# A change to a kernel

A Trainium2 kernel in Tile. Each change is traced through the code before it is run; then its result is given, and at the end why.

## The inputs

From the reference program:

~~~python
D_MODEL = 1024
BATCH = 1
SEQ = 256
DEPTH = 2
GRID_W = 64
CTX_LEN = 256
A_HEADS = 8
A_KV_HEADS = 2
A_HEAD_DIM = 64
A_WINDOW = 128
A_BLOCK = 128
ROPE_BASE = 10000.0
B_HEADS = 4
B_DK = 128
B_DV = 128
C_HEADS = 4
C_DK = 96
C_DV = 192
C_GATE_RANK = 16
C_GATE_TAU = 16.0
D_GROUPS = 4
D_GROUP_DIM = 64
CHUNK = 64
N_EXPERTS = 16
N_GROUPS = 4
E_PER_GROUP = N_EXPERTS // N_GROUPS
TOP_K = 2
D_FF = 512
N_EVEN = (DEPTH + 1) // 2
N_ODD = DEPTH // 2
A_Q = A_HEADS * A_HEAD_DIM
A_KV = A_KV_HEADS * A_HEAD_DIM
B_KW = B_HEADS * B_DK
B_VW = B_HEADS * B_DV
C_KW = C_HEADS * C_DK
C_VW = C_HEADS * C_DV
D_W = D_GROUPS * D_GROUP_DIM
IN_EVEN = A_Q + 2 * A_KV + 3 * B_KW + 2 * B_VW
MIX_EVEN = A_Q + B_VW
IN_ODD = 2 * C_KW + 2 * C_VW + 2 * C_GATE_RANK + D_W
MIX_ODD = C_VW + D_W
DEEPNORM_ALPHA = (2 * DEPTH) ** 0.25
DEEPNORM_BETA = (8 * DEPTH) ** -0.25
LN_EPS = 1e-5
NEG = -1e30
kernel_name = "hybrid_dit_swa_hgrn2_gla_fnet_moe"
_drawn_inputs = setup_inputs
def setup_inputs(seed: int = 0) -> dict:
    key = jax.random.key(seed)
    ks = jax.random.split(key, 24)
    f32 = jnp.float32
    D = D_MODEL
    def nrm(k, shape, scale):
        return jax.random.normal(k, shape, f32) * scale
    return {
        'x': nrm(ks[0], (BATCH, SEQ, D), 1.0),
        'c': nrm(ks[1], (BATCH, D), 1.0),
        'ctx': nrm(ks[2], (BATCH, CTX_LEN, D), 1.0),
        'c_ctx': nrm(ks[3], (D,), 1.0),
        'w_ada': nrm(ks[4], (DEPTH, D, 6 * D), 0.5 * D ** -0.5),
        'b_ada': nrm(ks[5], (DEPTH, 6 * D), 0.02),
        'ln_g': 1.0 + nrm(ks[6], (DEPTH, 2, D), 0.02),
        'ln_b': nrm(ks[7], (DEPTH, 2, D), 0.02),
        'w_in_even': nrm(ks[8], (N_EVEN, D, IN_EVEN), D ** -0.5),
        'attn_sink': nrm(ks[9], (N_EVEN, A_HEADS), 0.5),
        'hgrn_lb_logits': nrm(ks[10], (2, N_EVEN + 1, B_KW), 0.5),
        'hgrn_norm': 1.0 + nrm(ks[11], (N_EVEN, B_VW), 0.02),
        'w_out_even': nrm(ks[12], (N_EVEN, MIX_EVEN, D), DEEPNORM_BETA * MIX_EVEN ** -0.5),
        'w_in_odd': nrm(ks[13], (N_ODD, D, IN_ODD), D ** -0.5),
        'gla_gate_w': nrm(ks[14], (N_ODD, 2, C_GATE_RANK, C_KW), C_GATE_RANK ** -0.5),
        'gla_gate_b': nrm(ks[15], (N_ODD, 2, C_KW), 0.5),
        'gla_norm': 1.0 + nrm(ks[16], (N_ODD, C_VW), 0.02),
        'w_out_odd': nrm(ks[17], (N_ODD, MIX_ODD, D), DEEPNORM_BETA * MIX_ODD ** -0.5),
        'w_router': nrm(ks[18], (D, N_EXPERTS), D ** -0.5),
        'b_router': nrm(ks[19], (N_EXPERTS,), 0.01),
        'w_expert_gate': nrm(ks[20], (DEPTH, N_EXPERTS, D, D_FF), D ** -0.5),
        'w_expert_up': nrm(ks[21], (DEPTH, N_EXPERTS, D, D_FF), D ** -0.5),
        'w_expert_down': nrm(ks[22], (DEPTH, N_EXPERTS, D_FF, D), DEEPNORM_BETA * D_FF ** -0.5),
    }
def setup_inputs(seed=0):
    import zlib
    import numpy as np
    out = dict(_drawn_inputs(seed))
    spreads = {}
    factors = {'ctx': 3.476,
     'c_ctx': 2.684,
     'b_ada': 2.959,
     'attn_sink': 8.0,
     'hgrn_lb_logits': 3.048,
     'hgrn_norm': 33.391,
     'gla_gate_w': 5.016,
     'gla_gate_b': 3.971,
     'gla_norm': 45.571}
    for name, (base, spread) in spreads.items():
        noise = np.random.default_rng([zlib.crc32(name.encode()), seed]).standard_normal(out[name].shape)
        drawn = base * np.exp(spread * noise) if base else spread * noise
        out[name] = __import__('jax').numpy.asarray(drawn.astype(out[name].dtype))
    for name, factor in factors.items():
        out[name] = (out[name] * factor).astype(out[name].dtype)
    return out
~~~

## The kernel

This version passes the check below. Parts that the changes do not touch are left out, as marked.

~~~python
from contextlib import ExitStack, contextmanager
import numpy as np
import concourse.bass as bass
import concourse.tile as tile
from concourse import mybir
from concourse._compat import with_exitstack
FP = mybir.dt.float32
FR = mybir.dt.float32r
BF = mybir.dt.bfloat16
I32 = mybir.dt.int32
AF = mybir.ActivationFunctionType
OP = mybir.AluOpType
# ... lines 13 to 15 left out
D = 1024
# ... lines 17 to 20 left out
NW = 3
NX = 9
NR = 2 + NX + NW
NE_ = 4
DEPTH = 3
SEQ = [4 * (i % 4) + i // 4 for i in range(NE)]
def _consts():
# ... lines 28 to 30 left out
    def add(name, a):
# ... lines 32 to 37 left out
        parts.append(b)
# ... lines 39 to 66 left out
    same = (a // 64) == (b // 64)
# ... lines 68 to 105 left out
def hybrid_dit_kernel(ctx: ExitStack, tc: tile.TileContext, *aps, dbg=None, stop=99):
# ... lines 107 to 115 left out
    def pool(stack, name, bufs=1, side="left"):
        return stack.enter_context(tc.tile_pool(name=name, bufs=bufs, side=side, reuse_waits="tile"))
    cp = ctx.enter_context(tc.tile_pool(name="cp", bufs=1))
    wp = ctx.enter_context(tc.tile_pool(name="wp", bufs=NW))
    small = ctx.enter_context(tc.tile_pool(name="small", bufs=2))
    adap = ctx.enter_context(tc.tile_pool(name="adap", bufs=2))
    rp = ctx.enter_context(tc.tile_pool(name="rp", bufs=1, side="right", reuse_waits="tile"))
# ... lines 123 to 169 left out
    def load_w(src, k, n, pool=wp):
# ... lines 171 to 193 left out
    def norm_cols(lr):
# ... lines 195 to 198 left out
        yield
# ... lines 200 to 202 left out
        yield
    bz = cp.tile([128, 512], FP, name="bz")
    nc.gpsimd.memset(bz, 0.0)
    def ada_load(l, j, ring=None):
        src = w_ada[l][:, j * 512:(j + 1) * 512]
        ws = []
        for q in range(2):
            w = ring.tile([128, 4, 512]) if ring else wp.tile([128, 4, 512], FP, name="w", tag="w")
            nc.sync.dma_start(w, src[q * 512:(q + 1) * 512, :].rearrange("(k p) n -> p k n", p=128))
            ws.append(w)
        return ws, (l, j)
    def ada_part(ld):
        ws = ld[0]
# ... lines 216 to 222 left out
    def ada_col(l, j, ld=None):
        sb = adap.tile([128, 512], FP, name="adas", tag="adas")
        nc.scalar.copy(sb, ada_part(ld or ada_load(l, j)))
        ps = trt()
        for f in range(4):
            nc.tensor.matmul(ps[:, 2 * f:2 * f + 2], sb[:, f * 128:(f + 1) * 128], C("sel2"), start=True, stop=True,
                             skip_group_check=True)
        o = cols[:, l, SLOT[j // 2], (j % 2) * 4:(j % 2) * 4 + 4, :]
        nc.vector.tensor_tensor(o, ps[:, 0:8].rearrange("p (f r) -> p f r", r=2),
                                bcol[:, l, j, :, None].to_broadcast([128, 4, 2]), op=OP.add)
    def ada_row(l, j, dsts, add1=0.0, col=False, ld=None, bz_=None):
        ld = ld or ada_load(l, j)
# ... lines 235 to 239 left out
        yield
# ... lines 241 to 288 left out
    def ln_stats_act(a, junk):
# ... lines 290 to 293 left out
        nc.vector.tensor_scalar(mv[:, 1:2], sm[:, 0:1], -1.0 / D, None, op0=OP.mult)
        nc.vector.tensor_scalar(mv[:, 0:1], sm[:, 0:1], 1.0 / D, None, op0=OP.mult)
        nc.scalar.activation(junk, a, AF.Square, bias=mv[:, 1:2], accum_out=sm[:, 1:2])
        rstd_act(rs, sm[:, 1:2], 1.0 / D)
# ... lines 298 to 349 left out
    def affine_rows(p, l, i):
        g = p.tile([128, D], FP, name=f"lng{l}{i}")
        b = p.tile([128, D], FP, name=f"lnb{l}{i}")
# ... lines 353 to 370 left out
        ws = p.tile(shp, FP, name="rw0", bufs=1)
# ... lines 372 to 476 left out
            V.tensor_tensor(jt, ge[:, :, 0:NU], ge[:, :, 1:NU + 1], op=OP.subtract)
            V.scalar_tensor_tensor(rk, rj, -64.0, rk, op0=OP.mult, op1=OP.add)
            V.tensor_tensor(R, C("iota")[:, None, :].to_broadcast([128, 2, 64]),
                            rk[:, :, None].to_broadcast([128, 2, 64]), op=OP.is_equal)
            last = n == NB - 1
            if last:
                ci = self.p.tile([1, 2, 16], I32, name="rci")
                for q, w_ in enumerate((32, 64)):
                    V.tensor_scalar(ci[:, q], ps[0:1, 16:32], float(w_ - 1), None, op0=OP.add)
                    V.tensor_scalar(self.cni[:, q], ci[:, q], 5 + q, None, op0=OP.logical_shift_right)
                V.tensor_reduce(self.cni[:, 2, 0:1], self.cni[:, 1], axis=AX.X, op=OP.max)
            if self.l:
                gates(g)
                f = g[:, :, None]
            else:
                f = C(f"tok{NB}").rearrange("p (i b) -> p i b", i=2)[:, :, b:b + 1]
            V.tensor_tensor(jt, jt, f.to_broadcast([128, 2, NU]), op=OP.mult)
            V.tensor_tensor(Cm, OH[:, :, :, None].to_broadcast([128, 2, 16, NU]),
                            jt[:, :, None, :].to_broadcast([128, 2, 16, NU]), op=OP.mult)
            if self.l:
                for j in range(NU):
                    for o in (0, 64):
                        for i in range(2):
                            nc.tensor.matmul(self.tps[o:o + 64, j * 16:j * 16 + 16], R[:, i], Cm[:, i, :, j],
                                             start=n == 0 and i == 0 and j == 0, stop=last and i == 1,
                                             skip_group_check=True, tile_position=(0, o))
                if last:
                    V.tensor_copy(self.gt, self.tps[:, 0:16 * NU].rearrange("p (u e) -> p u e", u=NU))
                return
            for o in range(2):
                for i in range(2):
                    nc.tensor.matmul(self.tps[o * 64:o * 64 + 64, 0:8 * NU], R[:, i],
                                     Cm[:, i].rearrange("p e j -> p (e j)")[:, o::2], start=n == 0 and i == 0,
                                     stop=last and i == 1, skip_group_check=True, tile_position=(0, o * 64))
            if last:
                V.tensor_scalar(self.io[:, 1], self.tps[:, 0:8 * NU], float(NONE), None, op0=OP.add)
                V.tensor_scalar(self.io[:, 0], self.io[:, 1], NONE | (self.NT - 1), None, op0=OP.bitwise_and)
            gates(self.pw[:, :, b])
    def chunk_att(at, kt, qq, nb, d):
        ap = mmt()
        av = ap.rearrange("p (b t) -> p b t", b=4)
        msk = C("ub" if d else "uf").bitcast(u32)
        rng = []
        for i in range(4):
            ps, c0 = i * 32, (i // 2) * 64
            if (i % 2 == 0) != (d == 1):
                rng.append((ps, c0, c0 + 64))
            else:
                rng.append((ps, ps, ps + 32))
        for b in range(nb):
            for ps, lo, hi in rng:
                nc.tensor.matmul(av[ps:ps + 32, b, lo:hi], kt[:, b, ps:ps + 32], qq[:, b, 1, lo:hi], start=True,
                                 stop=True, skip_group_check=True, tile_position=(0, ps))
        for ps, lo, hi in rng:
            nc.vector.copy_predicated(at[ps:ps + 32, :, lo:hi],
                                      msk[ps:ps + 32, None, lo:hi].to_broadcast([32, nb, hi - lo]),
                                      av[ps:ps + 32, 0:nb, lo:hi])
    ORDER = ([0, 1, 2, 3, 4, 5, 6, 7], [3, 2, 1, 0, 7, 6, 5, 4])
    def mixer0(s0, sr):
        win = w_in_even[0]
        sc2 = rp.tile([128, 2, D], FP, name="sc2", tag="m", bufs=2)
        sh2 = rp.tile([128, 2, D], FP, name="sh2", tag="m", bufs=2)
        mA = pool(s0, "mA")
        g1 = mA.tile([128, 2, D], FP, name="g1")
        sx = ExitStack()
        mC = pool(sx, "mC", side="right")
        hx = mC.tile([128, 8, 512], FP, name="hx")
        qT = mC.tile([128, 4, 512], FP, name="qT")
        sm = s0.enter_context(ExitStack())
        m0 = pool(sm, "m0")
        zx = m0.tile([128, 4, D], FP, name="zx")
        z = zx.rearrange("p (d c) (e n) -> p d (c e) n", d=2, e=2)
        hqT, hi = hx[:, 0:4], hx[:, 4:8]
        gate = m0.tile([128, 4, 512], FP, name="gate")
        kT2 = [m0.tile([128, 2, 512], FR, name=f"kT{i}") for i in range(2)]
        v = m0.tile([128, 4, 128], FP, name="v")
        mk = m0.tile([128, 2, 128], BF, name="mk")
        idb = m0.tile([128, 128], BF, name="idb")
        snk = m0.tile([128, 8], FP, name="snk")
        def fill0():
# ... lines 557 to 562 stand in the diff
            xn, xT = zx, hx
            m2 = pool(sa, "m2", 2)
            sq_ = sa.enter_context(ExitStack())
            mq = pool(sq_, "mq0")
            att_c[0] = mq.tile([128, n1 - n0], FP, name="att_c")
            nc.scalar.dma_start(xn[:, 2:4, :], x[0].rearrange("(b p) n -> p b n", p=128))
            lds = [ada_load(0, j) for j in (2, 0)]
            nc.scalar.dma_start(xn[:, 0:2, :], ctxin[0].rearrange("(b p) n -> p b n", p=128))
            lds += [ada_load(0, j) for j in (3, 1)]
            for n, b in enumerate((2, 3, 0, 1)):
                normalize(xn[:, b, :], xn[:, b, :])
                xn_transpose(xT, xn[:, b, :], b)
                if n < 2:
                    ada_col(*lds[n][1], lds[n])
            modulate_split(0, xT, up, range(4))
            for ld in lds[2:]:
                ada_col(*ld[1], ld)
            wt = split_w(m2, win[:, 512:768], 8, 256)
            nc.sync.dma_start(att_c[0], cst_d[:, n0:n1])
            modulate_split(0, xT, up, range(4, 8))
            if "uT0" in dbg:
                ud = m1.tile([128, 8, 512], FP, name="ud")
                nc.vector.tensor_tensor(ud, up[0].bitcast(FP), up[1].bitcast(FP), op=OP.add)
                dump("uT0", ud)
            if stop < 1:
                return None
            row_bcast(snk, attn_sink[0:1, :])
            def feat(wt, o, dst_fn):
                ps = mmt()
                mm3(ps, lambda i, k: wt[i][:, k, o:o + 128], lambda i, k: up[i][:, k, :], 8)
                dst_fn(ps)
            def toks(wt, n, o, dst_fn, bp):
                ps = mmt()
                for i2 in range(2):
                    b = bp * 2 + i2
                    mm3(ps[:, i2 * n:(i2 + 1) * n], lambda i, k: up[i][:, k, b * 128:(b + 1) * 128],
                        lambda i, k: wt[i][:, k, o:o + n], 8)
                dst_fn(ps[:, 0:2 * n].rearrange("p (b n) -> p b n", b=2), bp)
            def rope(t):
                ps = trt()
                nc.tensor.matmul(ps[:, 0:256], C("perm"), t, start=True, stop=True)
                r = mq.tile([128, 256], FP, name="rot", tag="rot")
                nc.vector.tensor_tensor(r, ps[:, 0:256], C("sin"), op=OP.mult)
                nc.vector.tensor_tensor(t, t, C("cos"), op=OP.mult)
                nc.vector.tensor_tensor(t, t, r, op=OP.add)
            def low_bound():
                lr = mz.tile([4, 512], FP, name="lr")
                nc.scalar.dma_start(lr, lbl.rearrange("d i n -> (d i) n"))
                yield
                lt = trt()
                for q in range(4):
                    nc.tensor.transpose(lt[:, q * 4:q * 4 + 4], lr[:, q * 128:(q + 1) * 128], ident[0:4, 0:4])
                lc = mz.tile([128, 4, 2, 2], FP, name="lc")
                nc.vector.tensor_copy(lc, lt[:, 0:16].rearrange("p (q d i) -> p q d i", q=4, d=2))
                lm = mz.tile([128, 4, 2], FP, name="lm")
                nc.vector.tensor_tensor(lm, lc[:, :, :, 0], lc[:, :, :, 1], op=OP.max)
                for i in range(2):
                    nc.vector.tensor_tensor(lc[:, :, :, i], lc[:, :, :, i], lm, op=OP.subtract)
                nc.scalar.activation(lc, lc, AF.Exp)
                nc.vector.tensor_tensor(lm, lc[:, :, :, 0], lc[:, :, :, 1], op=OP.add)
                nc.vector.reciprocal(lm, lm)
                nc.vector.tensor_tensor(lm, lm, lc[:, :, :, 0], op=OP.mult)
                yield
                for d in range(2):
                    lp = mmt()
                    for q in range(4):
                        nc.tensor.matmul(lp[:, q * 128:(q + 1) * 128], lm[:, q, d:d + 1].to_broadcast([128, 128]), ident,
                                         start=True, stop=True, skip_group_check=True)
                    nc.scalar.copy(lb[:, d, :], lp)
                yield
            fl = fill0()
            kT = qT[:, 3, :]
            feat(wt, 0, lambda ps: nc.scalar.copy(kT, ps))
            rope(kT[:, 256:512])
            for kv in range(2):
                for hf in range(2):
                    nc.scalar.copy(kT2[0][hf * 64:hf * 64 + 64, kv, :], kT[kv * 64:kv * 64 + 64, :])
                for hf in range(2):
                    ks = slice(kv * 64, kv * 64 + 64)
# ... lines 642 to 703 left out
        with ExitStack() as sb:
            m2 = pool(sb, "m4", 2)
            tc.keep_in_program_order(nc.scalar.preload_act_table_set("natural_log_exp_and_others"))
            def att_scores(b, kv, rsum):
                W = 256 if b < 2 else 512
# ... lines 709 to 720 left out
                for g in range(4):
                    hh = kv * 4 + g
                    sp = mmt()
                    for i in range(2):
                        nc.tensor.matmul(sp[:, 0:W], Q[:, g, :], kT2[i][:, kv, 0:W], start=i == 0,
# ... lines 726 to 730 left out
                    nc.vector.tensor_reduce(nm[:, g:g + 1], sp[:, 0:W], axis=AX.X, op=OP.max)
                    nc.vector.tensor_scalar(nm[:, g:g + 1], nm[:, g:g + 1], snk[:, hh:hh + 1], -1.0, op0=OP.max,
                                            op1=OP.mult)
                    nc.scalar.activation(P[:, g, 0:W], sp[:, 0:W], AF.Exp, bias=nm[:, g:g + 1],
# ... lines 735 to 740 left out
            def att_values(b, Ps, ops):
                nk = 2 if b < 2 else 4
                for kb in range(nk):
                    pts = []
                    for kv in range(2):
# ... lines 746 to 749 left out
                        pts.append(m2.tile([128, 512], FP, name="pts", tag="pts", bufs=3))
# ... lines 751 to 755 left out
            def attention():
                for b in (2, 3, 0, 1):
                    rsum = m2.tile([128, 4, 2], FP, name="rsum", tag="rsum")
                    Ps = []
                    for kv in range(2):
                        Ps.append(att_scores(b, kv, rsum[:, :, kv]))
                        yield
# ... lines 763 to 774 left out
                    yield
            def hgrn(hd):
                hc = slice(hd * 128, hd * 128 + 128)
                qh, ats, Ss = [], [], []
                for d in range(2):
# ... lines 780 to 817 left out
                    yield
                    at = m2.tile([128, 4, 128], FP, name="at", tag="at")
# ... lines 820 to 835 left out
                    qh.append(qq)
                    ats.append(at)
                    Ss.append(S)
                    if d:
                        nc.vector.tensor_tensor(at, at, ats[0], op=OP.add)
                    yield
# ... lines 842 to 866 left out
                yield
            def side():
                for n in range(4):
                    next(fl, None)
                    yield
                router_prep(0, 2, m2)
                for _ in attention():
                    yield
                for _ in fl:
                    yield
# ... lines 877 to 898 left out
        for n in range(4):
            w = wp.tile([128, 8, 256], FP, name="w", tag="w")
# ... lines 901 to 909 left out
            wos.append(wo)
# ... lines 911 to 914 left out
        hx, hc = (rh.tile([128, 2, D], FP, name=n, tag=n) for n in ("hx", "hc"))
# ... lines 916 to 920 left out
        u_d = dr.tile([512, D], FP, name="u_d0")
        hT = wp.tile([128, 2, 8, 128], FP, name="w", tag="w")
        ub = wp.tile([128, 2, D], FP, name="w", tag="w")
        junk = po.tile([128, D], BF, name="junk")
# ... lines 925 to 943 left out
    def mixer1(s0, sr, h, rh, hc, y_d, pw, g2s, pre, ring):
# ... lines 945 to 954 left out
        def cols_w(o, n, ws=None):
# ... lines 956 to 965 left out
        with ExitStack() as sa:
            m1 = pool(sa, "n1")
            lnr = [m1.tile([128, D], FP, name=f"lnr{i}") for i in range(2)]
            gnb = m1.tile([128, 768], FP, name="gnb1")
            def y_load(b):
                yk = rp.tile([128, 2, D], FP, name="yk", tag="m", bufs=2)
# ... lines 972 to 975 left out
            def block(b, yk):
# ... lines 977 to 981 left out
                yield
                nc.vector.tensor_tensor(y, y, g2s[r], op=OP.mult)
                nc.vector.scalar_tensor_tensor(hb, hb, ALPHA, y, op0=OP.mult, op1=OP.add)
                yield
                scale_shift(hb, hb, lnr[0], lnr[1], ln_stats(hb))
                yield
# ... lines 988 to 991 left out
                yield
                xT = m1.tile([128, 8, 128], FP, name="xT1", tag="xT1", bufs=2)
                for q in range(2):
# ... lines 995 to 1006 left out
                    yield
                split(up[0][:, :, bs], up[1][:, :, bs], xT)
                yield
            def blocks(ba, bb, skew):
                ga, gb = block(ba, y_load(ba)), block(bb, y_load(bb))
                for _ in range(skew):
                    next(ga)
                    yield
                for _ in ga:
                    next(gb)
                    yield
                for _ in gb:
                    yield
            wt = cols_w(1568, 256, pre)
            for i in range(2):
                nc.sync.dma_start(lnr[i], (ln_g, ln_b)[i][0, 1:2, :].to_broadcast([128, D]))
# ... lines 1023 to 1048 left out
        free = hc.rearrange("p b n -> p (b n)")
# ... lines 1050 to 1060 left out
        g12 = rp.tile([128, 2, D], FP, name="g2", tag="g2")
        g2, g1 = g12[:, 0], g12[:, 1]
        IT = 1.0 / 16
        def kvr_w(i):
            o = 296 * i
            wt = cols_w(384 + o, 296)
            for b in range(4):
                toks(wt, 296, b, lambda ps, b: (nc.scalar.copy if b % 2 else nc.vector.tensor_copy)(
                    kvr[:, b, o:o + 296], ps))
                yield
        def decays():
# ... lines 1072 to 1075 left out
            for d in range(2):
                for b in (2, 3, 0, 1):
# ... lines 1078 to 1084 left out
                    yield
        def z_cols():
            wt = cols_w(2336, 256)
            for b in (2, 3):
                toks(wt, 256, b, lambda ps, b: nc.vector.tensor_copy(zz[:, b - 2, :], ps))
                yield
        def fourier():
            dft = wp.tile([128, _DFT.shape[1]], FP, name="w", tag="w")
            nc.sync.dma_start(dft, dft_d)
            for fc in range(2):
# ... lines 1095 to 1104 left out
                yield
        def gla(hd):
# ... lines 1107 to 1114 left out
            for d in range(2):
# ... lines 1116 to 1139 left out
                yield
# ... lines 1141 to 1143 left out
                yield
# ... lines 1145 to 1148 left out
                for n in range(7):
# ... lines 1150 to 1162 left out
                    if n in (3, 6):
                        yield
                qh.append(qq)
                ats.append(at)
                Ss.append(S)
# ... lines 1168 to 1186 left out
            for b in range(2):
                nc.vector.scalar_tensor_tensor(og[:, b, vc], ops[:, b * 192:(b + 1) * 192], rr[:, b:b + 1],
                                               gate[:, b, vc], op0=OP.mult, op1=OP.mult)
            yield
        def weave(*gens):
            gens = list(gens)
            while gens:
                for g in list(gens):
                    if next(g, gens) is gens:
                        gens.remove(g)
        def both(*gens):
            for g in gens:
                yield from g
        def ada_g():
            for j, t in ((4, g1), (5, g1), (10, g2), (11, g2)):
                yield from ada_row(1, j, [("rowc", t)])
                yield
        def prep():
            router_prep(1, 1, m2)
            yield
        for _ in kvr_w(3):
            pass
        weave(both(kvr_w(0), kvr_w(1)), decays())
        weave(gla(0), gla(3), both(kvr_w(2), z_cols()))
        weave(gla(1), gla(2), both(fourier(), ada_g(), prep()))
        mix = [rp.tile([128, 8, 256], FR, name=f"mix1{i}", tag="m", bufs=2) for i in range(2)]
        for k in range(6):
            tp = trt()
            for b in range(2):
                nc.tensor.transpose(tp[:, b * 128:(b + 1) * 128], og[:, b, k * 128:(k + 1) * 128], ident)
            split(mix[0][:, k, :], mix[1][:, k, :], tp[:, 0:256])
        fm_ = fm.rearrange("p (c n) -> p c n", c=2)
        split(mix[0][:, 6:8, :], mix[1][:, 6:8, :], fm_)
        if "mixT1" in dbg:
            mx = m2.tile([128, 8, 256], FP, name="mx1", bufs=1)
            nc.vector.tensor_tensor(mx, mix[0].bitcast(FP), mix[1].bitcast(FP), op=OP.add)
            dump("mixT1", mx)
        sm.close()
        wr_ = pool(sr, "wr1", side="right")
        ring.slots += [lambda sh, dt: wr_.tile(sh, dt, name="wx", tag="w", bufs=NE_)] * NE_
        ring.load_more(NE_)
        po = pool(s0, "po1")
        wos = []
        for n in range(4):
            w = load_w(w_out_odd[0][:, n * 256:(n + 1) * 256], 8, 256)
            wo = [po.tile([128, 8, 256], FR, name=f"wo1{i}", tag=f"wo{i}", bufs=4) for i in range(2)]
            split(wo[0], wo[1], w)
            wos.append(wo)
        lnr = affine_rows(po, 1, 0)
        hT = wp.tile([128, 2, 8, 128], FP, name="w", tag="w")
        rt = Router(1, 2, pool(s0, "rt1", 2))
        def first(n, b):
            bs, hb = slice(n * 128, n * 128 + 128), h[b]
            out_proj(h, b, lambda i, k: mix[i][:, k, bs], wos, g1, po)
            h_transpose(hT[:, n], hb)
            rt.logits(n, 0, hT[:, n])
            st = ln_stats(hb, True)
            scale_shift(hb, hb, *lnr, st)
            t = rt.normed(n, 0, st)
            return n, b, hb, ln_stats(hb, True), t
        uh, ul = (p.tile([128, 2, D], FR, name=f"u{i}", tag=t) for i, (p, t) in enumerate(((rh, "hc"), (wr_, "ul"))))
        def second(n, b, hb, st, t):
            rt.choose(n, n, 0, st, t)
            nb = small.tile([128, 1], FP, name="nb", tag="nb")
            nc.vector.scalar_tensor_tensor(nb, st[0], -1.0, st[1], op0=OP.mult, op1=OP.mult)
            for i in range(2):
                cs = slice(i * 512, i * 512 + 512)
                u = po.tile([128, 512], FP, name="opt", tag="opt", bufs=2)
                nc.scalar.activation(u, hb[:, cs], AF.Identity, bias=nb, scale=st[1])
                split(uh[:, n, cs], ul[:, n, cs], u)
        for a in [first(n, b) for n, b in enumerate((2, 3))]:
            second(*a)
        return g2, g1, rt, uh, ul
    class Ring:
        def __init__(self, l):
            self.l, self.slots, self.n, self.loads, self.W = l, [], 0, [], {}
            self.todo = []
            for e, before in zip(SEQ + [None], [None] + SEQ):
                self.todo += [(e, i, q) for i in range(2) for q in range(2) if e is not None]
# ... lines 1266 to 1275 stand in the diff
        def load_more(self, n, after=None):
            for e, i, q in self.todo[:n]:
                src = (w_gate, w_up, w_down)[i][self.l, e]
                k, m = (4, 512) if i < 2 else (2, 1024)
                w = self.tile([128, k, m])
                ins = nc.sync.dma_start(w, src[q * k * 128:(q + 1) * k * 128, :].rearrange("(k p) n -> p k n", p=128))
                self.loads.append(ins)
                for a in [after] + self.loads[-1 - DEPTH:-DEPTH]:
                    if a is not None:
                        tc.add_manual_dep(ins.ins, a.ins.name,
                                          mybir.DependencyInfo(mybir.DependencyClass.Sync, mybir.DependencyReason.DATA),
                                          reason="a short queue of loads")
                self.W.setdefault(e, []).append(w)
            del self.todo[:n]
    def zeros(ps, zb):
        nc.tensor.matmul(ps, zb, zb[:, None, :].to_broadcast([128, ps.shape[1] // 128, 128]), start=True, stop=True)
    def mid(hs, hp):
        nc.scalar.activation(hs, hp[0:64, :], AF.Silu)
        nc.vector.tensor_tensor(hs, hs, hp[64:128, :], op=OP.mult)
    def hpose(p, tp, hs, tag, o=0):
        r = hs.shape[0]
        for k in range(4):
            nc.tensor.transpose(tp[:, k * r:(k + 1) * r], hs[:, k * 128:(k + 1) * 128], ident[o:o + r, o:o + r])
        hT = p.tile([128, 4, r], FP, name="hT", tag=tag, bufs=1)
        nc.vector.tensor_copy(hT, tp[:, 0:4 * r].rearrange("p (k t) -> p k t", k=4))
        return hT
    def up(hp, xT, ws):
        for k in range(8):
            for i in range(2):
                nc.tensor.matmul(hp[i * 64:i * 64 + 64, :], xT(k), ws[2 * i + k // 4][:, k % 4, :],
                                 start=k == 0, stop=k == 7, skip_group_check=True, tile_position=(0, i * 64))
    def down(yp, hT, ws):
        for k in range(4):
            for n in range(2):
                nc.tensor.matmul(yp[n * 64:n * 64 + 64, :], hT[:, k, :],
                                 ws[4 + k // 2][:, k % 2, n * 512:(n + 1) * 512],
                                 start=k == 0, stop=k == 3, skip_group_check=True, tile_position=(0, n * 64))
    POOL, PE, ACT, DVE = (mybir.EngineType.Pool, mybir.EngineType.PE, mybir.EngineType.Activation,
                          mybir.EngineType.DVE)
    def moe0(s0, u_d, rt, ring):
        NT, NU, cni, io = rt.NT, rt.NU, rt.cni, rt.io
# ... lines 1317 to 1324 stand in the diff
        y_d = dr.tile([2 * NT, D], FP, name="y_d")
        xg = [xp_.tile([128, D], FP, name=f"xg{i}") for i in range(3)]
# ... lines 1327 to 1333 stand in the diff
            nc.vector.memset(t, 0.0)
            nc.scalar.dma_start(t[0:2, :], b_ada[0:1, (10 + i) * 512:(11 + i) * 512].to_broadcast([2, 512]))
        for t in xg + [xo_, yo] + yss:
            nc.gpsimd.memset(t, 0.0)
        zb = xp_.tile([128, 128], BF, name="zb")
        nc.vector.memset(zb, 0.0)
        load_more(nx)
        turn = [0]
        def bank():
            turn[0] += 1
            return (trt if turn[0] % 2 else act)()
        def count(e, *engines):
            return nc.values_load(cni[0:1, 0, e:e + 1], engines=engines,
                                  skip_runtime_bounds_check_because="a count of at most NT tokens, for branches only")
        with ExitStack() as es:
            e2p = pool(es, "e4p0", 2)
            def gather(t, col):
                return nc.gpsimd.indirect_dma_start(out=t, out_offset=None, in_=u_d[:, :],
                                                    in_offset=bass.IndirectOffsetOnAxis(ap=col, axis=0),
                                                    bounds_check=NT - 1, oob_is_err=False)
            def scatter(ys, dcol):
                nc.gpsimd.indirect_dma_start(out=y_d[:, :],
                                             out_offset=bass.IndirectOffsetOnAxis(ap=dcol, axis=0),
                                             in_=ys, in_offset=None, bounds_check=2 * NT - 1, oob_is_err=False)
            def xpose(xt):
                xT = e2p.tile([128, 8, 128], FP, name="xT", tag="xT")
                for q in range(2):
                    xp = trt()
                    for k in range(4):
                        kk = q * 4 + k
                        nc.tensor.transpose(xp[:, k * 128:(k + 1) * 128], xt[:, kk * 128:(kk + 1) * 128], ident)
                    (nc.vector.tensor_copy if q else nc.scalar.copy)(xT[:, q * 4:q * 4 + 4, :],
                                                                    xp.rearrange("p (k t) -> p k t", k=4))
                return [xT[:, :, 0:64], xT[:, :, 64:128]]
            def chunks(xT):
                return lambda k: xT[:, k, :]
            def rows_out(ys, yp):
                for n in range(2):
                    ns, rs_ = slice(n * 512, n * 512 + 512), slice(n * 64, n * 64 + 64)
                    (nc.vector.tensor_copy if n else nc.scalar.copy)(ys[:, ns], yp[rs_, :])
            NP = NU // 2
            def gathers(n):
                e = SEQ[n]
                return gather(xg[n % 3], io[:, 0, e * NP:e * NP + 1])
            def gather3(n):
                e = SEQ[n]
                with tc.If(count(e, POOL) > 4):
                    gather(xo[n % 2], io[0:64, 0, e * NP + 1:e * NP + 2])
            def scatters(e, ys):
                scatter(ys, io[:, 1, e * NP:e * NP + 1])
                with tc.If(count(e, POOL) > 4):
                    scatter(yo[0:64, :], io[0:64, 1, e * NP + 1:e * NP + 2])
            def unit_up(m, ws):
                xp = act()
                xT2 = e2p.tile([128, 8, 64], FP, name="xT2", tag="xT2", bufs=1)
                for k in range(8):
                    nc.tensor.transpose(xp[:, k * 64:(k + 1) * 64], xo[m][:, k * 128:(k + 1) * 128],
                                        ident[m * 64:m * 64 + 64, m * 64:m * 64 + 64])
                nc.vector.tensor_copy(xT2, xp.rearrange("p (k t) -> p k t", k=8))
                hp2 = bank()
                up(hp2, chunks(xT2), ws)
                mid(hs2[m], hp2)
            def unit_down(m, ws):
                hT2 = hpose(e2p, bank(), hs2[m], "hT2", 64)
                yp2 = bank()
                down(yp2, hT2, ws)
                rows_out(yo[0:64, :], yp2)
            def first_up(n, xT, nu):
                ws = W[SEQ[n]]
                hp = [mmt() for _ in range(2)]
                hs = e2p.tile([128, 512], FP, name="hs", tag="hs", bufs=2)
                zeros(hp[1], zb)
                up(hp[0], chunks(xT[0]), ws)
                with tc.If(nu > 2):
                    up(hp[1], chunks(xT[1]), ws)
                    with tc.If(nu > 4):
                        unit_up(n % 2, ws)
                for j in range(2):
                    mid(hs[j * 64:j * 64 + 64, :], hp[j])
                return hs
            def then_down(n, hT, nu):
                e = SEQ[n]
                ws = W.pop(e)
                ys = yss[n % 2]
                yp = [mmt() for _ in range(2)]
                down(yp[0], hT[0], ws)
                rows_out(ys[0:64, :], yp[0])
                with tc.If(nu > 2):
                    down(yp[1], hT[1], ws)
                    rows_out(ys[64:128, :], yp[1])
                    with tc.If(nu > 4):
                        unit_down(n % 2, ws)
                scatters(e, ys)
                load_more(6)
            def large():
                with tc.If(nc.values_load(cni[0:1, 2, 0:1], min_val=1, max_val=NU) > 3):
# ... lines 1430 to 1438 stand in the diff
                                unit_up(0, ws)
                                unit_down(0, ws)
                                scatter(yo[0:64, :], dc[:, 1])
                            unit(1, slice(e * NP + 1, e * NP + 2))
                            with tc.If(nv > 4):
                                with tc.For_i(2, NP, 1) as jv:
# ... lines 1445 to 1451 stand in the diff
            for n in range(NE + 1):
                before = hs
                if n < NE:
                    if n + 2 < NE:
                        gathers(n + 2)
                    if n + 1 < NE:
                        gather3(n + 1)
                    nus[n] = count(SEQ[n], PE, ACT, DVE)
                    hs = first_up(n, xTs.pop(0), nus[n])
                if n:
                    hT = hpose(e2p, bank(), before, "hT")
                    hT = [hT[:, :, 0:64], hT[:, :, 64:128]]
                if n + 1 < NE:
                    xTs.append(xpose(xg[(n + 1) % 3]))
# ... lines 1466 to 1477 stand in the diff
            for ld in lds[2:]:
                ada_col(*ld[1], ld)
        return y_d, [g2[:, 0], g2[:, 1]], pre
    def moe1(s0, us, ul, rt, g2, ys, ring):
        NT, NU, cni, r1, gt = rt.NT, rt.NU, rt.cni, rt.r1, rt.gt
        NB = len(us)
        nx = NX + 1 - len(ring.slots)
        wx = pool(s0, "wx1")
        ring.slots += [lambda sh, dt: wx.tile(sh, dt, name="wx", tag="w", bufs=nx)] * nx
        ring.slots += [lambda sh, dt: rp.tile(sh, dt, name="wm", tag="m", bufs=2)] * 2
        ring.slots += [lambda sh, dt: wp.tile(sh, dt, name="w", tag="w")] * NW
        W, load_more = ring.W, ring.load_more
        ep = pool(s0, "e3p1")
        zb = ep.tile([128, 128], BF, name="zb")
        nc.vector.memset(zb, 0.0)
        io1 = ep.tile([128, 64], FP, name="io1")
        nc.vector.tensor_scalar(io1, C("iota"), 1.0, None, op0=OP.add)
        Y = ep.tile([128, 2, D], FR, name="Y")
        load_more(nx + 2 + NW)
        accs = [[mmt() for _ in range(2)] for _ in us]
        turn = [0]
        def bank():
            turn[0] += 1
            return (trt if turn[0] % 2 else act)()
        def select(sel, e0, step, j=0):
            r = r1[:, :, e0::step] if step else r1[:, :, e0:e0 + 1]
            shp = [128, NB, r.shape[2], 64]
            if j:
                for b in range(NB):
                    nc.vector.tensor_scalar(sel[:, b, 0], io1, float(64 * j), r1[:, b, e0:e0 + 1], op0=OP.add,
                                            op1=OP.is_equal)
            else:
                nc.vector.tensor_tensor(sel, io1[:, None, None, :].to_broadcast(shp), r[:, :, :, None].to_broadcast(shp),
                                        op=OP.is_equal)
        def columns(ps, k, sel):
            for b in range(NB):
                for i, u in enumerate((us[b], ul[b])):
                    nc.tensor.matmul(ps, u[:, k * 128:(k + 1) * 128], sel[:, b].rearrange("p e s -> p (e s)"),
                                     start=b == 0 and i == 0, stop=b == NB - 1 and i == 1, skip_group_check=True)
        with ExitStack() as es:
            e2p = pool(es, "e4p1")
            def half_group(sel, q):
                xT = e2p.tile([128, 4, 256], FP, name="xT", tag="xT", bufs=3)
                for c in range(2):
                    ps = bank()
                    for i in range(2):
                        columns(ps[:, i * 256:(i + 1) * 256], q * 4 + c * 2 + i, sel)
                    for i in range(2):
                        k = q * 4 + c * 2 + i
                        s1, s0_ = cols[:, 1, 3, k, 0:1], cols[:, 1, 2, k, 0:1]
                        o, src = xT[:, c * 2 + i, :], ps[:, i * 256:(i + 1) * 256]
                        if i:
                            nc.scalar.activation(o, src, AF.Identity, bias=s0_, scale=s1)
                        else:
                            nc.vector.tensor_scalar(o, src, s1, s0_, op0=OP.mult, op1=OP.add)
                return xT
            def seats(sel):
                ps = bank()
                wT = e2p.tile([128, 2, 256], FR, name="wT", tag="wT", bufs=2)
                for m in range(2):
                    for b in range(NB):
                        s = sel[:, b, 2 * m:2 * m + 2].rearrange("p e s -> p (e s)").bitcast(FP)
                        nc.tensor.transpose(ps[:, m * 256 + b * 128:m * 256 + (b + 1) * 128], s, ident)
                nc.vector.tensor_copy(wT, ps.rearrange("p (m t) -> p m t", m=2))
                return wT
            def group(g):
                sel = e2p.tile([128, NB, 4, 64], FR, name="sel", tag="sel")
                select(sel, g, 4)
                a = half_group(sel, 0)
                yield
                b = half_group(sel, 1)
                G[g] = a, b, seats(sel)
                yield
            def row_out(y, yp, e, j, n):
                rs_ = slice(n * 64, n * 64 + 64)
                nc.vector.scalar_tensor_tensor(y, yp[rs_, :], gt[rs_, j, e:e + 1], g2[rs_, n * 512:(n + 1) * 512],
                                               op0=OP.mult, op1=OP.mult)
            def parts(halves=(slice(0, D),)):
                for cs in halves:
                    split(Y[:, 0, cs], Y[:, 1, cs], ys[:, cs])
# ... lines 1558 to 1609 left out
            for n in range(NE + 1):
                if n < NE:
                    e = SEQ[n]
                    ws = W[e]
# ... lines 1614 to 1630 left out
                if n:
                    e = SEQ[n - 1]
                    ws = W.pop(e)
                    o = (n - 1) % 2 * 64
                    y = ys[o:o + 64, :]
# ... lines 1636 to 1649 left out
                    load_more(6)
            in_order(start, (PE, ACT, DVE))
            with tc.If(nc.values_load(cni[0:1, 2, 0:1], min_val=1, max_val=NU) > 2):
                for e in range(NE):
                    nv = nc.values_load(cni[0:1, 1, e:e + 1], min_val=0, max_val=NU)
                    with tc.If(nv > 2):
                        ring.todo.extend((e, i, q) for i in range(3) for q in range(2))
                        load_more(6)
                        ws = W.pop(e)
# ... lines 1659 to 1678 left out
    with ExitStack() as s0:
        ring = Ring(1)
        g2, g1, rt, uh, ul = mixer1(s0, sr, h, rh, hc, y_d, rt.pw, g2, pre, ring)
    with ExitStack() as s0:
        accs, last = moe1(s0, *([u[:, b, :] for b in range(2)] for u in (uh, ul)), rt, g2, g1, ring)
        lnr = ring.tile([128, 2, D])
        for i, eng in enumerate((nc.sync, nc.scalar)):
            eng.dma_start(lnr[:, i, :], (ln_g, ln_b)[i][1, 1:2, :].to_broadcast([128, D]))
# ... lines 1687 to 1694 left out
        m1, r1 = ln_stats_act(h1, pc.tile([128, D], BF, name="junk"))
# ... lines 1696 to 1708 left out
def kernel(**inputs):
# ... lines 1710 to 1714 left out
    for name, a in feed:
        arrays[f"in_{name}_dram"] = a
        args.append(nc.dram_tensor(f"in_{name}_dram", a.shape, mybir.dt.from_np(a.dtype), kind="ExternalInput").ap())
    args.append(nc.dram_tensor("out_0_dram", (1, 256, 1024), FP, kind="ExternalOutput").ap())
# ... lines 1719 to 1722 left out
~~~

## The check

Each version is built for the chip and then run in the instruction-level simulator with its race detector on. The run must end, and the outputs must be finite and agree with the reference within bounds. A version can fail by a data race, a semaphore race, a deadlock, NaN or inf, wrong values, a read of memory that it has not written, or a refusal by the build. The simulator fills memory that was never written with NaN and refuses most reads of bytes that still belong to an earlier tile. Tile gives a tile its slot at its first write; tiles of one tag take their slots in the order in which the code first writes them, while other ready work may be reordered; a deadlock over slots is found when the kernel is built.

## Change 1, to the kernel above

~~~diff
--- before.py
+++ after.py
@@ -557,6 +557,9 @@
             rc = ("rowc", "rowx")
             for j, t, add1 in ((4, g1, 0.0), (5, g1, 0.0), (6, sh2, 0.0), (7, sh2, 0.0), (8, sc2, 1.0), (9, sc2, 1.0)):
                 yield from ada_row(0, j, [(rc[r], t[:, r]) for r in range(2)], add1, j // 2 in SLOT)
+            for j in (6, 7, 8, 9):
+                ada_col(1, j)
+                yield
         with ExitStack() as sa:
             m1 = pool(sa, "m1")
             up = [m1.tile([128, 8, 512], FR, name=f"uT{i}") for i in range(2)]
@@ -1266,10 +1269,10 @@
                 self.todo += [(before, 2, q) for q in range(2) if before is not None]
         @contextmanager
         def others(self, n):
-            kept, self.slots, self.n = (self.slots, self.n), [self.slots[(self.n + i) % len(self.slots)]
+            kept, self.W, self.loads, self.slots, self.n = (self.W, self.loads, self.slots, self.n), {}, [], [self.slots[(self.n + i) % len(self.slots)]
                                                               for i in range(len(self.slots) - n)], 0
             yield
-            self.slots, self.n = kept
+            self.W, self.loads, self.slots, self.n = kept
         def tile(self, shape, dt=FP):
             self.n += 1
             return self.slots[(self.n - 1) % len(self.slots)](shape, dt)
@@ -1317,8 +1320,8 @@
         nx = NX - len(ring.slots)
         wx = pool(s0, "wx0")
         ring.slots += [lambda sh, dt: wx.tile(sh, dt, name="wx", tag="w", bufs=nx)] * nx
+        ring.slots += [lambda sh, dt: wp.tile(sh, dt, name="w", tag="w")] * NW
         ring.slots += [lambda sh, dt: rp.tile(sh, dt, name="wm", tag="m", bufs=2)] * 2
-        ring.slots += [lambda sh, dt: wp.tile(sh, dt, name="w", tag="w")] * NW
         W, load_more = ring.W, ring.load_more
         xp_ = pool(s0, "e3p0")
         yo = xp_.tile([128, D], FP, name="yo")
@@ -1327,7 +1330,8 @@
         xo_ = xp_.tile([128, D], FP, name="xo")
         xo = [xo_[0:64, :], xo_[64:128, :]]
         hs2 = [yo[64:128, i * 512:(i + 1) * 512] for i in range(2)]
-        yss = [xp_.tile([128, D], FP, name=f"ys{i}") for i in range(2)]
+        yst = xp_.tile([128, 2, D], FP, name="ys")
+        yss = [yst[:, 0], yst[:, 1]]
         dc = xp_.tile([64, 2, 1], I32, name="dc")
         bzs = [xp_.tile([128, 512], FP, name=f"bz{i}") for i in range(2)]
         for i, t in enumerate(bzs):
@@ -1430,9 +1434,9 @@
                     for e in range(NE):
                         nv = nc.values_load(cni[0:1, 1, e:e + 1], min_val=0, max_val=NU)
                         with tc.If(nv > 3):
-                            ring.todo.extend((e, i, q) for i in range(3) for q in range(2))
+                            ring.todo[:0] = [(e, i, q) for i in range(3) for q in range(2)]
                             load_more(6)
-                            ws = W.pop(e)
+                            ws = ring.W.pop(e)
                             def unit(o, col):
                                 nc.vector.tensor_copy(dc, io[o * 64:o * 64 + 64, :, col])
                                 gather(xo[0], dc[:, 0])
@@ -1445,7 +1449,11 @@
                                     for o in range(2):
                                         unit(o, bass.ds(jv + e * NP, 1))
             nus = {}
-            load_more(2 + NW, [gathers(n) for n in range(2)][0])
+            f = [gathers(n) for n in range(2)][0]
+            with ring.others(nx):
+                ring.slots.append(lambda sh, dt: yst)
+                large()
+            load_more(2 + NW, f)
             gather3(0)
             xTs = [xpose(xg[0])]
             hs = None
@@ -1466,12 +1474,8 @@
                 if n:
                     then_down(n - 1, hT, nus[n - 1])
             g2 = rp.tile([128, 2, D], FP, name="g2", tag="g2")
-            lds = [ada_load(l, j, ring) for l, j in ((0, 10), (0, 11), (1, 2), (1, 0))]
-            with ring.others(8):
-                large()
-            lds += [ada_load(1, j, ring) for j in (3, 1)]
+            lds = [ada_load(l, j, ring) for l, j in ((0, 10), (0, 11), (1, 2), (1, 0), (1, 3), (1, 1))]
             pre = [load_w(w_in_odd[0][q * 512:(q + 1) * 512, 1568:1824], 4, 256) for q in range(2)]
-            lds += [ada_load(1, j, ring) for j in (6, 7, 8, 9)]
             for ld, bz_ in zip(lds, bzs):
                 for _ in ada_row(*ld[1], [(("rowc", "rowx")[r], g2[:, r]) for r in range(2)], ld=ld, bz_=bz_):
                     pass
~~~

### Trace

1. The hunks, in order.
- Hunk 1 (`fill0`): adds `ada_col(1, j)` for j = 6..9 with a `yield` each. Touches `wp` tag "w" (two tiles per call, 3 slots), `adap` tag "adas", a `trt()` bank, and `cols[:, 1, SLOT[3]]`, `cols[:, 1, SLOT[4]]`.
- Hunk 2 (`Ring.others`): also swaps `self.W` for `{}` and `self.loads` for `[]` inside the block, and restores them after.
- Hunk 3 (`moe0`): ring order becomes wx × nx, wp × 3, rp "m" × 2.
- Hunk 4: `yss` becomes the two halves of one tile `yst` [128, 2, 1024].
- Hunk 5 (`large`): the six loads go to the front of `todo`, and the pop is `ring.W.pop(e)`.
- Hunk 6: `large()` moves ahead of the expert loop, inside `ring.others(nx)`, with `yst` appended as a slot. `load_more(2 + NW, f)` follows it.
- Hunk 7: removes the later `large()`, merges six `ada_load` calls, and drops the ring loads of (1, 6..9).

2. Hunk 1. Does the generator reach the new calls? `side()` ends with `for _ in fl: yield`, which drains it unless the driver stops early; the driver of `side()` is left out. Each call takes two "w" tiles and consumes them in `ada_part` at once, the same lifetime as the `ada_row` calls before it, so at most two of three slots are added to whatever else holds "w". `SLOT[3]` and `SLOT[4]` are keys already used through `lds[2:]`. The readers `cols[:, 1, 3, k]` and `cols[:, 1, 2, k]` in `moe1` come far later in program order. `fill0` itself writes `cols` of layer 0 only, so no write collides.

3. Slot list inside `others(nx)`. `nx = NX - len(ring.slots)`. Write p for the slots already present, so the ring has p + nx + 5 = 14 = `NR` slots. The printed `load_more(nx)` leaves `self.n` = nx plus the earlier loads, which is 9 if the p earlier slots were each loaded once; those lines are left out. `others(nx)` keeps 14 − nx slots starting at `self.n`, and one more is appended.
- With p = 0, nx = 9, the list is wp, wp, wp, rp, rp, `yst`: six slots for six loads per expert.
- With p > 0 the list also includes p slots that hold prefetched weights of SEQ[0], which are read only after `large()`. An allocation there would wait on later readers.
The appended sixth slot only makes sense for p = 0, and the count 5 + 1 = 6 agrees with that.

4. Run `large()` with six slots. For e = 0, `todo[:0]` receives (0,0,0), (0,0,1), (0,1,0), (0,1,1), (0,2,0), (0,2,1). `load_more(6)` takes exactly these and `del self.todo[:n]` removes them, so the main queue is intact. Loads 0–2 go to wp, loads 3 and 4 to rp "m", load 5 to `yst`. For e = 1, `self.n` = 6 and 6 mod 6 = 0, so the same mapping repeats through e = 15. Shapes: i < 2 gives [128, 4, 512], 8 KiB per partition. i = 2 gives [128, 2, 1024], so load 5 matches `yst` [128, 2, 1024] exactly. Load 4 is also 8 KiB and fits tag "m", whose tiles are [128, 2, D] fp32. `down` reads `ws[5][:, k % 2, n*512:(n+1)*512]`, inside `yst`.

5. Dictionary aliasing. `W` in `moe0` is bound to the original dict. Inside `others`, `load_more` fills the fresh `self.W`, and `ring.W.pop(e)` reads that one. The prefetched `W[SEQ[0]]` (six tiles) and `W[SEQ[1]]` (partial) are untouched. After the block `self.W` is the original object again, so `W[SEQ[n]]` sees later appends. Because `self.loads` is `[]` inside, `self.loads[-1 - DEPTH:-DEPTH]` names only loads traced inside `large()`. After restoration the post-`If` loads chain only to unconditional loads. A chain from expert e's first loads back to expert e − 1's sibling `If` is formed the same way as before the change.

6. Are the wp and rp slots free when `large()` wants them? Before the change, `load_more(2 + NW, ...)` at this very point took three wp and two rp "m" slots ahead of any expert, so their earlier holders do not depend on the expert loop. Inside `large()` each expert's five tiles are released after its `unit_down` reads, before the next expert allocates. After the block `self.n` = 9 again, and `load_more(5, f)` takes indices 9..13: wp × 3, rp × 2. The manual edge to `f` points to a gather traced before the `If`, so it runs backwards in program order only.

7. The reordered ring in the main loop. The ring is consumed in turn, and each position maps to its own pool with as many buffers as positions: 9, 3 and 2. Loads total 16 × 6 = 96, and 96 mod 14 = 12. The six `lds` calls take 12 tiles at indices 12, 13, 0..9, which is rp, rp, wx × 9, wp. `pre` then takes two wp tiles through `load_w`. Live wp tiles number 1 + 2 = 3 = `NW`, so the reordering fits exactly, and the earlier wp holders (loads 93 to 95 at indices 9 to 11, the last two expert SEQ[15]'s down weights) are released by the last `then_down`. The rp "m" tiles hold (0,10), consumed first by `ada_row`. With the old order this position would have needed three wp tiles before `pre`; hunk 3 removes that.

8. Shared scratch with `large()` running first. `xo_`, `yo` and both `yss` halves are memset on GpSimd before it, so the first reads see zeros, and `yst` is fully written. `io` and `cni` come from the router and `u_d` from `mixer0`, before `moe0`. `large()` leaves finite data in `xo[0]`, `yo` and `yst`. In the main loop, `ys[64:128]` may be skipped when `nu <= 2` and then holds weight values rather than zeros. Those rows carry the `NONE` index, beyond `bounds_check=2 * NT - 1`, and are dropped, as stale rows of expert n − 2 already were. `large()` scatters rows of units 3 and up, disjoint from the main loop's units 0..2, so the order of writes to `y_d` does not change its content. Tile orders the DMA write to `yst`, the matmul reads and the later `rows_out` writes through the tile's access history.

9. Tags first written inside the conditional. `xT2` and `hT2` (bufs=1) were already first written inside `If(nu > 4)`. New is that wp and "m" slots pass from tiles inside a possibly untaken `If` to the following loads; wp slots did pass out of `large()` to later loads before. Space shrinks or stays: `yst` equals the two old tiles, 8 KiB.

10. Weighing. No certain fault appears. The slot counts close exactly (six in step 4, three wp in step 7), given p = 0, which rests on unprinted lines. The riskiest new access is the weight load into `yst` inside nested `If` blocks, closed by its shape match with `k, m = (2, 1024)` and by the scatter's `bounds_check`. A slot deadlock at build is the next most likely outcome. The forecast is a pass.

Verdict before the run: it passes the check (chance of passing: 66 in 100).

### Result

The version passed the check. It also gave the right result on a Trainium2 chip.

## Why change 1 passed

A near version deadlocked:

~~~text
DeadlockException: Deadlock detected!
Tile wx_4495 (needed by I-4479, BassTileConditionalBlock from kernel.py::1432) is waiting for a slot of tag 'w' of pool 'wx0' (bufs=9); only 8 of that tag's slots are held (by wx_4440, wx_4442, wx_4444, wx_4446, wx_4448, wx_4450, wx_4452, wx_4454), but this control-flow block can't start until as many are free as its body uses.
If the tiles on a line above must be live at the same time, raise bufs= for their tag or give some of them another tag.
  line 1721, in kernel: with tile.TileContext(nc) as tc:
~~~

From that version to this one:

~~~diff
--- before.py
+++ after.py
@@ -1331,5 +1331,6 @@
         xo = [xo_[0:64, :], xo_[64:128, :]]
         hs2 = [yo[64:128, i * 512:(i + 1) * 512] for i in range(2)]
-        yss = [xp_.tile([128, D], FP, name=f"ys{i}") for i in range(2)]
+        yst = xp_.tile([128, 2, D], FP, name="ys")
+        yss = [yst[:, 0], yst[:, 1]]
         dc = xp_.tile([64, 2, 1], I32, name="dc")
         bzs = [xp_.tile([128, 512], FP, name=f"bz{i}") for i in range(2)]
@@ -1341,5 +1342,5 @@
         zb = xp_.tile([128, 128], BF, name="zb")
         nc.vector.memset(zb, 0.0)
-        load_more(nx - 1)
+        load_more(nx)
         turn = [0]
         def bank():
@@ -1450,7 +1451,8 @@
             nus = {}
             f = [gathers(n) for n in range(2)][0]
-            with ring.others(nx - 1):
+            with ring.others(nx):
+                ring.slots.append(lambda sh, dt: yst)
                 large()
-            load_more(3 + NW, f)
+            load_more(2 + NW, f)
             gather3(0)
             xTs = [xpose(xg[0])]
~~~

The weak point is which pools `large()` draws from once it runs ahead of the expert loop. The rule comes from the message: a conditional block "can't start until as many are free as its body uses".

In the near version `load_more(nx - 1)` fills 8 of the 9 `wx0` slots with gate and up weights of `SEQ[0]` and `SEQ[1]`. `ring.others(nx - 1)` then yields one `wx`, three `wp` and two `rp` slots, so every expert's branch takes a `wx` tile. The block at line 1432 of that version, the outer `tc.If` of `large()`, counted more than the one free slot. The eight holders are read only by `first_up`, which must follow `large()`: its `unit_up` uses `xo`, `yo` and the single `xT2` slot after `large()` does. I-4479 never gets wx_4495.

Here `load_more(nx)` and `ring.others(nx)` leave `wx0` out of the block. It uses `wp` × 3 and "m" × 2, whose holders finish earlier. `ring.slots.append(lambda sh, dt: yst)` gives the sixth load an existing [128, 2, 1024] tile, which needs no slot.

The original `ring.others(8)` also took `wx` slots, and others had holders traced before it. Those holders were `ada_load` tiles, whose readers likely do not wait on `large()`.

The trace in hindsight. Steps 3 and 6 decided it: six slots, none from `wx0`. `bufs=9` in the message confirms step 3's guessed p = 0. Step 6 argued release per expert and missed the rule on slots free at block start.

False:
- Step 2, "writes `cols` of layer 0 only": `ada_col(1, j)` writes layer 1.
- Step 5, "`W[SEQ[0]]` (six tiles)": nine loads give five, and four to `SEQ[1]`.
- Step 7, "three wp tiles before `pre`": indices 12, 13, 0..9 of the old order give two.
- Step 9, "New is that wp and "m" slots pass": `others(8)` covered indices 6..11, and `ada_load(1, 1)` then took an "m" slot.

Steps 2, 7 and 8 rested on left-out lines (`side()` driver, `load_w`, `NONE`).

To carry over. When a `tc.If` block that allocates tiles is moved ahead of the readers of prefetched tiles, list each tag its body draws from and check that those slots can be free at the block's start. One free slot of a tag reused across nested branches did not satisfy the build here.
